# A change to a kernel

A Trainium2 kernel in Tile. Each change is traced through the code before it is run; then its result is given, and at the end why.

## The inputs

From the reference program:

~~~python
D_MODEL = 1024
BATCH = 1
SEQ = 256
DEPTH = 2
GRID_W = 64
CTX_LEN = 256
MIX = 256
N_BRANCH = 4
RET_HEADS = 4
RET_HEAD_DIM = MIX // RET_HEADS
CHUNK = 128
POOL_WINDOWS = (2, 4, 8, 16)
POOL_GROUP = MIX // len(POOL_WINDOWS)
FFT_GROUPS = 4
FFT_GROUP_DIM = MIX // FFT_GROUPS
D_FF = -(-8 * D_MODEL // (3 * 256)) * 256
IN_WIDTH = 9 * MIX + N_BRANCH * D_MODEL
ROPE_BASE = 10000.0
EPS = 1e-6
kernel_name = 'hybrid_retention_conv_fourier_pool_dit_block'
_drawn_inputs = setup_inputs
def setup_inputs(seed: int = 0) -> dict:
    key = jax.random.key(seed)
    ks = jax.random.split(key, 16)
    nrm = lambda k, shape, s: jax.random.normal(k, shape, jnp.float32) * s
    base_decay = jnp.asarray(np.log(2.0 ** (5 + np.arange(RET_HEADS)) - 1.0).astype(np.float32))
    return {
        'x': nrm(ks[0], (BATCH, SEQ, D_MODEL), 1.0),
        'c': nrm(ks[1], (BATCH, D_MODEL), 1.0),
        'ctx': nrm(ks[2], (BATCH, CTX_LEN, D_MODEL), 1.0),
        'c_ctx': nrm(ks[3], (D_MODEL,), 1.0),
        'w_mod': nrm(ks[4], (DEPTH, D_MODEL, 6 * D_MODEL), 0.5 * D_MODEL ** -0.5),
        'b_mod': nrm(ks[5], (DEPTH, 6 * D_MODEL), 0.02),
        'norm_g': 1.0 + nrm(ks[6], (DEPTH, 4, D_MODEL), 0.02),
        'w_in': nrm(ks[7], (DEPTH, D_MODEL, IN_WIDTH), D_MODEL ** -0.5),
        'ret_decay': base_decay[None, None, :] + nrm(ks[8], (DEPTH, 2, RET_HEADS), 0.1),
        'conv_w': nrm(ks[9], (DEPTH, 3, MIX), 3 ** -0.5),
        'pool_w': nrm(ks[10], (DEPTH, len(POOL_WINDOWS), POOL_GROUP, POOL_GROUP), POOL_GROUP ** -0.5),
        'pool_scale': 1.0 + nrm(ks[11], (DEPTH, MIX), 0.02),
        'w_branch': nrm(ks[12], (DEPTH, N_BRANCH, MIX, D_MODEL), MIX ** -0.5),
        'w_o': nrm(ks[13], (DEPTH, D_MODEL, D_MODEL), D_MODEL ** -0.5),
        'ffn_w_up': nrm(ks[14], (DEPTH, D_MODEL, 2 * D_FF), D_MODEL ** -0.5),
        'ffn_w_down': nrm(ks[15], (DEPTH, D_FF, D_MODEL), D_FF ** -0.5),
    }
def setup_inputs(seed=0):
    import zlib
    import numpy as np
    out = dict(_drawn_inputs(seed))
    spreads = {}
    factors = {}
    for name, (base, spread) in spreads.items():
        noise = np.random.default_rng([zlib.crc32(name.encode()), seed]).standard_normal(out[name].shape)
        drawn = base * np.exp(spread * noise) if base else spread * noise
        out[name] = __import__('jax').numpy.asarray(drawn.astype(out[name].dtype))
    for name, factor in factors.items():
        out[name] = (out[name] * factor).astype(out[name].dtype)
    return out
~~~

## The kernel

This version passes the check below. Parts that the changes do not touch are left out, as marked.

~~~python
# ... lines 1 to 4 stand in the diff
from concourse._compat import with_exitstack
F32 = mybir.dt.float32
F32R = mybir.dt.float32r
BF16 = mybir.dt.bfloat16
AF = mybir.ActivationFunctionType
ALU = mybir.AluOpType
AX = mybir.AxisListType
PSUM = bass.MemoryType.PSUM
DRAM = bass.MemoryType.DRAM
P = 128
D = 1024
KC = D // P
SEQ = 256
MIX = 256
HEADS = 4
DH = 64
NBR = 4
DFF = 2816
NF = DFF // P
DEPTH = 2
EPS = 1e-6
LOG2E = 1.4426950408889634
VROW = 528
# ... lines 28 to 38 stand in the diff
    def __init__(self, blocks, fn, free=None, tick=True):
        self.blocks, self.fn, self.tick = blocks, fn, tick
        self.free = blocks if free is None else free
class Weights:
    RAW, RING, AHEAD = 3, 4, 2
# ... lines 44 to 57 stand in the diff
        if old is not None and not (old.hi is not None if old.split else old.done):
            return False
        b.raw = self.rawp.tile([P, 1280], F32, tag="raw", name=f"raw_{b.name}")[:, : b.n]
        self.nc.sync.dma_start(b.raw, b.src)
        self.loaded += 1
        return True
# ... lines 64 to 86 stand in the diff
            while self.loaded < len(self.blocks) and self._load():
# ... lines 88 to 94 stand in the diff
    nc = tc.nc
    def pool(name, bufs=1, stack=ctx, **kw):
        return stack.enter_context(tc.tile_pool(name=name, bufs=bufs, reuse_waits="tile", **kw))
    cst = pool("cst")
    dram = pool("scr", space=DRAM)
    sm = pool("sm", 4)
    md = pool("md")
    hp = pool("hp")
    rawp = pool("rawp", Weights.RAW)
    ring = pool("ring", Weights.RING)
    ps_a = pool("ps_a", 4, space=PSUM)
    ps_b = pool("ps_b", 3, space=PSUM)
    ps_m = pool("ps_m", 1, space=PSUM)
    banks = {"a": ps_a, "b": ps_b, "m": ps_m}
    def bank(tag, name, shape=None):
        t = banks[tag].tile([P, 512], F32, tag=tag, name=name)
        return t if shape is None else cut(t, shape)
    def cut(t, shape):
# ... lines 113 to 121 left out
    def load(pl, shape, src, name, eng=None, **kw):
        t = pl.tile(shape, F32, name=name, **kw)
        (eng or nc.sync).dma_start(t, src)
        return t
    def split(hi, lo, src):
        nc.scalar.activation(hi, src, AF.Copy)
        nc.vector.tensor_tensor(lo, src, hi.bitcast(F32), op=ALU.subtract)
# ... lines 129 to 132 left out
    sides = []
    def tick(n=2):
# ... lines 135 to 141 left out
    ident = load(cst, [P, P], a["c_ident"], "ident", nc.scalar)
# ... lines 143 to 151 left out
    two = cst.tile([P, 2 * PIECE], F32, name="two")
# ... lines 153 to 158 left out
    mods = {}
# ... lines 160 to 174 left out
        return [cst.tile([P, 2, KC], F32, name=f"{n}{l}{g}") for n in ("am", "sh")]
    def mod_cols(l, g, half, tiles, rows):
        pt = bank("b", f"modt{l}{g}{half}", [4, 64])
# ... lines 178 to 180 left out
        am, sh = tiles
        ks = slice(4 * half, 4 * half + 4)
# ... lines 183 to 189 left out
    def mod_end(l, g):
        if g < 2:
            rows = md.tile([P, 512], F32, tag="rows", name="modrows")
            nc.scalar.activation(rows, mods[l, g], AF.Copy)
            yield
            tiles = mod_tiles(l, g)
            for half in range(2):
                mod_cols(l, g, half, tiles, rows)
            mods[l, g] = tiles
        else:
            rows = load(md, [P, 512], a["b_row"][l], "brow", tag="rows")
            gain = load(md, [P, 512], a["g_row"][l], "gain", tag="gain")
            nc.vector.tensor_tensor(rows, mods[l, g], rows, op=ALU.add)
            nc.vector.tensor_tensor(rows, rows, gain, op=ALU.mult)
            nc.sync.dma_start(gscr[l], rows)
            yield
    def mod_steps(l, g):
        res = []
        for k in range(KC):
            bl = [Block(a["w_mod"][l, g, k, h], f"mod{l}{g}{k}{h}", split=False) for h in range(2)]
            def fn(k=k, bl=bl):
                for h in range(2):
                    mod_mm(l, g, k, h, bl[h].raw)
                if k == KC - 1:
                    sides.append(mod_end(l, g))
# ... lines 215 to 221 stand in the diff
    vscr = [dram.tile([DEPTH * HEADS, VROW], F32, name=f"vscr{i}") for i in range(2)]
    kdec = cst.tile([P, DEPTH, 2, 2, HEADS], F32, name="kdec")
    def decays():
        n = 18
        t = lambda name: cst.tile([P, n], F32, name=name)
        neg, mag, e, den, s, s2, pol, lg = (t(x) for x in ("dneg", "dmag", "de", "dden", "ds", "ds2", "dpol", "dlg"))
        nc.vector.tensor_scalar(neg, rd, -1.0, None, op0=ALU.mult)
        nc.vector.tensor_tensor(mag, neg, rd, op=ALU.min)
        nc.vector.tensor_scalar(mag, mag, LOG2E, None, op0=ALU.mult)
        nc.gpsimd.tensor_tensor(e, two[:, :n], mag, op=ALU.pow)
        yield
        nc.vector.tensor_scalar(den, e, 2.0, None, op0=ALU.add)
        nc.vector.reciprocal(den, den)
        nc.vector.tensor_tensor(s, e, den, op=ALU.mult)
        nc.vector.tensor_tensor(s2, s, s, op=ALU.mult)
        nc.vector.tensor_scalar(pol, s2, 1.0 / 19.0, None, op0=ALU.mult)
        for c in (17, 15, 13, 11, 9, 7, 5, 3):
            nc.vector.scalar_tensor_tensor(pol, pol, 1.0 / c, s2, op0=ALU.add, op1=ALU.mult)
        nc.vector.scalar_tensor_tensor(pol, pol, 1.0, s, op0=ALU.add, op1=ALU.mult)
        nc.vector.tensor_scalar(neg, rd, 0.0, None, op0=ALU.min)
        nc.vector.scalar_tensor_tensor(lg, pol, -2.0, neg, op0=ALU.mult, op1=ALU.add)
        nc.vector.tensor_scalar(lg, lg, LOG2E, None, op0=ALU.mult)
# ... lines 244 to 258 left out
        nc.gpsimd.tensor_tensor(v, two, y, op=ALU.pow)
# ... lines 260 to 264 left out
    def square(src, acc):
        junk = sm.tile([P, 512], BF16, tag="junk", name="junk", bufs=1)
        nc.scalar.activation(junk, src, AF.Square, scale=1.0 / 32.0, accum_out=acc)
    def rstd2(ss):
        ms = sm.tile([P, 1], F32, tag="ms", name="ms")
        nc.vector.tensor_scalar(ms, ss[:, 0:1], ss[:, 1:2], EPS, op0=ALU.add, op1=ALU.add)
        r = sm.tile([P, 1], F32, tag="rs", name="rs")
        nc.gpsimd.tensor_tensor(r, ms, mhalf[:, 0:1], op=ALU.pow)
        return r
    def pair(name):
        return sm.tile([P, 2], F32, tag="ss", name=name, bufs=6)
    halves = [slice(0, 512), slice(512, 1024)]
    def modulate(todo, s, am, sh, h):
        sl = slice(s * SEQ, (s + 1) * SEQ)
        fs = []
        for n, (k, src) in enumerate(todo):
            f = sm.tile([P, SEQ], F32, tag="hf", name="hf", bufs=4)
            sc, b = am[:, s, k : k + 1], sh[:, s, k : k + 1]
            if n % 4 == 1:
                nc.scalar.activation(f, src, AF.Identity, scale=sc, bias=b)
            else:
                nc.vector.tensor_scalar(f, src, sc, b, op0=ALU.mult, op1=ALU.add)
            fs.append(f)
        for (k, _), f in zip(todo, fs):
            split(h[0][k][:, sl], h[1][k][:, sl], f)
    def new_h(T, name):
        return [
            [hp.tile([P, T], F32R, tag=f"h{x}{k}", name=f"{name}{x}{k}") for k in range(KC)]
            for x in ("hi", "lo")
# ... lines 294 to 346 stand in the diff
        NT = T // P
        ptag = ["b"]
        outer, early, late = ExitStack(), ExitStack(), ExitStack()
        P_ = {}
        steps = []
        def rt(tag, shape, name, bufs=1):
            n = 1
            for x in shape:
                n *= x
            return cut(P_["t"].tile([P, n], F32, tag=tag, name=name, bufs=bufs), shape)
        def ot(shape, name):
# ... lines 358 to 368 stand in the diff
            vt.extend(rt(f"v{s}", [2, HEADS, DH], f"v{l}{s}") for s in range(2))
            fix["kt"] = rt("kt", [2, MIX], f"kt{l}")
            fix["pw"] = t.tile([P, 2, P], F32, name=f"pw{l}")
            nc.vector.memset(fix["pw"], 0.0)
        def fixed():
            t = P_["t"]
            fix["rope"] = load(t, [P, 2, SEQ], a["c_rope"], f"rope{l}")
            fix["inv"] = load(t, [P, 2, SEQ], a["c_inv"], f"inv{l}")
            fix["fcs"] = load(t, [P, 2 * P], a["c_fd"], f"fcs{l}")
            fix["fcn"] = load(t, [P, 2, 2, SEQ], a["c_fn"], f"fcn{l}")
            for c in range(2):
                for j in range(2):
                    b = slice(j * DH, (j + 1) * DH)
                    nc.sync.dma_start(fix["pw"][b, c, b], a["pool_w"][l, 2 * c + j])
        def proj(blk, name, ks=range(KC), ps=None, cols=slice(0, T)):
            if ps is None:
                ps = bank(ptag[0], name)[:, :T]
            for k in ks:
                sl = slice(k * P, (k + 1) * P)
# ... lines 388 to 407 left out
        def kv_ctx(blks):
            ps = [bank("b", f"kvps{t}") for t in range(2)]
            for k in range(KC):
                sl = slice((k % 2) * 512, (k % 2 + 1) * 512)
                w = blks[k // 2]
                for t in range(2):
                    ts = slice(SEQ + t * P, SEQ + (t + 1) * P)
# ... lines 415 to 419 left out
        def v_step(blks):
            ps = [bank(ptag[0], f"vps{l}{i}", [2, MIX]) for i in range(NT // 2)]
            for t in range(NT):
                ts = slice(t * P, (t + 1) * P)
                for k in range(KC):
                    sl = slice((k % 4) * MIX, (k % 4 + 1) * MIX)
# ... lines 426 to 463 left out
        def retention(c):
# ... lines 465 to 472 left out
            if l == 0:
                pt = bank("a", f"ktp{c}", [2, P])
# ... lines 475 to 498 left out
            st = rt("st", [2 * DH], "st")
            nc.scalar.activation(st, pst, AF.Copy)
            nc.vector.tensor_tensor(qd, qd, qT[:, :SEQ].unsqueeze(1).to_broadcast([P, 2, SEQ]), op=ALU.mult)
            def scores(s):
                sl = slice(s * SEQ, (s + 1) * SEQ)
                am = []
                for j in range(2):
                    pss = bank("a", f"sc{l}{c}{s}{j}", [2, SEQ])
                    for jt in range(2):
                        lo = s * SEQ + jt * P
# ... lines 509 to 515 left out
            def heads(s, am):
                sl = slice(s * SEQ, (s + 1) * SEQ)
                py = bank("a", f"y{l}{c}{s}")[:, :SEQ]
                n = 4 if s == 0 else 2
                for j in range(2):
                    todo = [(vt[s][:, jt, 2 * c + j, :], am[j][:, jt, :]) for jt in range(2)]
# ... lines 522 to 541 left out
            def normed(s, ys, rx):
                pr = bank("a", f"yr{l}{c}{s}")[:, :SEQ]
                for t in range(2):
                    ts = slice(t * P, (t + 1) * P)
# ... lines 546 to 548 left out
                sl = slice(s * SEQ, (s + 1) * SEQ)
                split(br[0][0][c][:, sl], br[0][1][c][:, sl], gy)
            yield
            am = {}
            for s in range(NS - 1, -1, -1):
                am[s] = scores(s)
                yield
                am[s] = heads(s, am[s])
                yield
            rx = {s: variance(s, am[s]) for s in am}
            yield
            for s in am:
                normed(s, am[s], rx[s])
        def fourier(blk, c):
            ps = proj(blk, f"fu{l}{c}")
            u = ot([T], "fu")
            nc.scalar.activation(u, ps, AF.Copy)
            def rest():
                yield
                pf = []
                for s in range(NS):
                    pa = bank("a", f"fa{l}{c}{s}", [2, 2 * P])
# ... lines 571 to 577 stand in the diff
                    pb = bank("a", f"fb{l}{c}{s}")[:, :SEQ]
                    for n in range(4):
                        t, j = n // 2, n % 2
                        nc.tensor.matmul(
                            pb,
                            lhsT=pf[s][:, t, j * P : (j + 1) * P],
                            rhs=fix["fcn"][:, t, j, :],
                            start=(n == 0),
                            stop=(n == 3),
                        )
                    sl = slice(s * SEQ, (s + 1) * SEQ)
                    split(br[2][0][c][:, sl], br[2][1][c][:, sl], pb)
            sides.append(rest())
        PW = SEQ + 16
        def pooling(blk, c):
            ps = proj(blk, f"pu{l}{c}")
            up = ot([NS, PW], "up")
            nc.vector.memset(up[:, :, 0:8], 0.0)
            nc.vector.memset(up[:, :, 8 + SEQ :], 0.0)
            nc.scalar.activation(up[:, :, 8 : 8 + SEQ], ps.rearrange("p (s n) -> p s n", n=SEQ), AF.Copy)
            s2 = ot([NS, PW], "s2")
            nc.vector.tensor_tensor(s2[:, :, 1:PW], up[:, :, 0 : PW - 1], up[:, :, 1:PW], op=ALU.add)
            z = ot([NS, SEQ], "z")
            at = lambda x, r, o: x[r, :, 8 + o : 8 + o + SEQ]
            lo_, hi_ = slice(0, DH), slice(DH, P)
# ... lines 603 to 653 left out
        def add(fn, cb, *args):
# ... lines 655 to 667 left out
        def qkg_steps():
            for c in range(2):
                add(rotated, K + c, False, c)
                add(rotated, Q + c, True, c)
                add(g_step, G + c, c)
        def rest_steps():
            for c in range(2):
                add(fourier, FU + c, c)
            for c in range(2):
                add(pooling, PU + c, c)
            conv_steps()
        steps.append(Step([], begin, tick=False))
        if l == 0:
            v_steps()
            steps.append(Step([], fixed, tick=False))
            qkg_steps()
        else:
            steps.append(Step([], lambda: set_tag("a"), tick=False))
            v_steps()
            steps.append(Step([], fixed, tick=False))
            qkg_steps()
# ... lines 689 to 695 stand in the diff
            sg = P_["m"].tile([P, T], F32, tag="sg", name="sg", bufs=3)
            nc.scalar.activation(sg, ps, AF.Sigmoid)
            pb = bank("b", f"pb{l}{m}{i}")[:, :T]
            for c in range(2):
                sl = slice(1024 + c * P, 1024 + (c + 1) * P)
                mm3(pb, (blk.hi[:, sl], blk.lo[:, sl]), (br[i][0][c], br[i][1][c]), c == 0, c == 1)
            if m not in mg:
                mg[m] = P_["m"].tile([P, T], F32, tag="mg", name="mg")
                nc.vector.tensor_tensor(mg[m], sg, pb, op=ALU.mult)
            else:
                nc.vector.tensor_tensor(sg, sg, pb, op=ALU.mult)
# ... lines 707 to 821 stand in the diff
            if b not in pps:
                pps[b] = bank(tag, f"up{l}{b}")[:, :T]
            for k in range(KC):
                sl = slice(k * P, (k + 1) * P)
                mm3(
                    pps[b][:, cols],
                    (blk.hi[:, sl], blk.lo[:, sl]),
                    (h[0][k][:, cols], h[1][k][:, cols]),
# ... lines 830 to 833 left out
        def up_a(f):
            sg = P_["t"].tile([P, T], F32, tag="sg", name="fsg")
            nc.scalar.activation(sg, pps[f], AF.Sigmoid)
            nc.vector.tensor_tensor(sg, sg, pps[f], op=ALU.mult)
            sgs[f] = sg
        def up_u(f):
            sg, u = sgs.pop(f), pps[NF + f]
            sf = P_["t"].tile([P, SEQ], F32, tag="sf", name="sf")
            nc.vector.tensor_tensor(sf, sg[:, :SEQ], u[:, :SEQ], op=ALU.mult)
            if NS == 2:
                sc = P_["s"].tile([P, SEQ], F32, name=f"sc{f}")
                nc.vector.tensor_tensor(sc, sg[:, SEQ:], u[:, SEQ:], op=ALU.mult)
                sc_.append(sc)
            hi = P_["s"].tile([P, SEQ], F32R, name=f"shi{f}")
            lo = P_["s"].tile([P, SEQ], F32R, name=f"slo{f}")
            split(hi, lo, sf)
            sh_.append(hi)
            sl_.append(lo)
        def up_block(b):
            return Block(a["w_up"][l, b], f"up{l}{b}")
        fs = list(range(NF))
        if NS == 2:
            lat, ctx_ = slice(0, SEQ), slice(SEQ, T)
            first = [(f, b, up_block(b)) for f in fs[:2] for b in (f, NF + f)]
# ... lines 858 to 864 stand in the diff
                    (up_a if b == f else up_u)(f)
# ... lines 866 to 872 stand in the diff
                def fn(f=f, b=b, blk=blk):
# ... lines 874 to 937 stand in the diff
            outer.close()
        return steps, close
    def drain_sides():
        while sides:
            tick()
    def weave(steps, extra, first, last):
        res, extra, n, put = [], list(extra), 0, 0
        total = len(extra)
        for st in steps:
            res.append(st)
            if st.blocks and st.tick:
                n += 1
                while extra and put < total * (n - first) / (last - first):
                    res.append(extra.pop(0))
                    put += 1
        assert not extra
        return res
    h = {}
    def get_h(key, T):
        def fn():
            if key not in h:
                h[key] = new_h(T, f"h{key}")
            return h[key]
        return fn
    first = [
        [Block(a["w_mod"][0, 0, k, half], f"mod00{k}{half}", split=False) for k in range(KC)] for half in range(2)
    ]
    h0 = get_h(0, 512)()
    xn, xt = {}, {}
    def x_load(ts):
        for t in ts:
            src = a["x"] if t < 2 else a["ctx"]
            xn[t] = load(x0, [P, D], src[(t % 2) * P : (t % 2 + 1) * P, :], f"x{t}")
    def x_norm(ts):
        for t in ts:
            ss = pair("ss0")
            for n in range(2):
                square(xn[t][:, halves[n]], ss[:, n : n + 1])
            r = rstd2(ss)
            nc.vector.tensor_scalar(xn[t], xn[t], r[:, 0:1], None, op0=ALU.mult)
    def x_turn(s):
        for k in range(KC):
            pt = bank("a", f"x0t{s}{k}")[:, :SEQ]
            for i, t in enumerate((2 * s, 2 * s + 1)):
                nc.tensor.transpose(pt[:, i * P : (i + 1) * P], xn[t][:, k * P : (k + 1) * P], ident)
            xt[s, k] = x0.tile([P, SEQ], F32, name=f"x0s{s}{k}")
            nc.vector.tensor_copy(xt[s, k], pt)
    steps = []
    tiles = mod_tiles(0, 0)
    def mod_first(half, k):
        mod_mm(0, 0, k, half, first[half][k].raw)
        if k == KC - 1:
            hs = slice(64 * half, 64 * half + 64)
            rows = md.tile([P, 512], F32, tag=("rows", "gain")[half], name="modrows")
            nc.scalar.activation(rows[hs], mods[0, 0][hs], AF.Copy)
            mod_cols(0, 0, half, tiles, rows)
    def hidden0(s, half):
# ... lines 995 to 1022 stand in the diff
    class Later:
        def __init__(self, key):
# ... lines 1025 to 1036 stand in the diff
        for b in st.blocks:
            if id(b) not in had:
# ... lines 1039 to 1047 stand in the diff
        if st.tick:
            tick()
    drain_sides()
    end3()
def _layouts(v):
    import numpy as np
    c = np.ascontiguousarray
    d = {"x": c(v["x"][0]), "ctx": c(v["ctx"][0])}
    d["c_in"] = c(np.stack([v["c"][0].reshape(KC, P).T, v["c_ctx"].reshape(KC, P).T], 1))
    wm = v["w_mod"].reshape(DEPTH, KC, P, 12, 512)[:, :, :, list(MOD_ORDER)]
    wm = wm.reshape(DEPTH, KC, P, 3, 2, 2, 512).transpose(0, 3, 1, 4, 2, 5, 6)
    d["w_mod"] = c(wm).reshape(DEPTH, 3, KC, 2, P, 1024)
    b = v["b_mod"].reshape(DEPTH, 6, KC, P)[:, [0, 1, 3, 4]]
    d["b_col"] = c(b.transpose(3, 0, 1, 2))
    d["g_col"] = c(v["norm_g"][:, [0, 2]].reshape(DEPTH, 2, KC, P).transpose(3, 0, 1, 2))
    rows = v["b_mod"].reshape(DEPTH, 12, 512)[:, [4, 5, 10, 11]]
    d["b_row"] = c(np.repeat(rows, 32, axis=1))
    rows = v["norm_g"][:, [1, 3]].reshape(DEPTH, 4, 512)
    d["g_row"] = c(np.repeat(rows, 32, axis=1))
    wi = v["w_in"].reshape(DEPTH, KC, P, 50, P).transpose(0, 3, 2, 1, 4)
    d["w_in"] = c(wi).reshape(DEPTH, 50, P, 1024)
# ... lines 1069 to 1087 left out
def _constants():
# ... lines 1089 to 1113 left out
    fn = np.stack([np.cos(ph), -np.sin(ph)], 1) / 128.0
# ... lines 1115 to 1121 left out
def kernel(**inputs):
# ... lines 1123 to 1128 left out
    for name, x in feed.items():
        arrays[f"in_{name}"] = x
        args[name] = nc.dram_tensor(f"in_{name}", x.shape, mybir.dt.from_np(x.dtype), kind="ExternalInput").ap()
# ... lines 1132 to 1136 left out
~~~

## The check

Each version is built for the chip and then run in the instruction-level simulator with its race detector on. The run must end, and the outputs must be finite and agree with the reference within bounds. A version can fail by a data race, a semaphore race, a deadlock, NaN or inf, wrong values, a read of memory that it has not written, or a refusal by the build. The simulator fills memory that was never written with NaN and refuses most reads of bytes that still belong to an earlier tile. Tile gives a tile its slot at its first write; tiles of one tag take their slots in the order in which the code first writes them, while other ready work may be reordered; a deadlock over slots is found when the kernel is built. The race detector takes semaphore waits and drains, with what follows from them, as order. Queue order serves between TensorE's matmuls and transposes, except in the row-tile case below; on another engine it does not order a compute instruction's write after an earlier compute instruction's read, whatever the distance. It also counts as data races, when nothing orders them, two engines on one PSUM bank and 32-partition quadrant, reads included; two matmuls from different row tiles of one tiling mode into one bank and quadrant; and two Pool instructions in which different Q7 cores both read or both write the same 16 partitions, the cores being counted from each operand's start partition. A wait on an engine's compute instruction covers its earlier compute instructions. Most reads of SBUF or PSUM bytes last written under another tensor's name are refused, padding included.

## Change 1, to the kernel above

~~~diff
--- before.py
+++ after.py
@@ -1,4 +1,5 @@
 from contextlib import ExitStack
+from functools import partial
 import concourse.bass as bass
 import concourse.tile as tile
 from concourse import mybir
@@ -28,11 +29,10 @@
 PIECE = 33
 MOD_ORDER = (0, 2, 1, 3, 6, 8, 7, 9, 4, 5, 10, 11)
 Q, K, V, G, BG, CG, XV, FU, PU, GATE = 0, 2, 4, 6, 8, 10, 12, 14, 16, 18
-KEEP = (2, 4, 3)
-SPLIT = 8
+KEEP = 4
 class Block:
-    def __init__(self, src, name, n=1024, split=True, pool=None):
-        self.src, self.name, self.n, self.split, self.pool = src, name, n, split, pool
+    def __init__(self, src, name, n=1024, split=True):
+        self.src, self.name, self.n, self.split = src, name, n, split
         self.raw = self.hi = self.lo = None
         self.done = False
 class Step:
@@ -44,14 +44,13 @@
     def __init__(self, nc, raw, ring, blocks):
         self.nc, self.rawp, self.ring = nc, raw, ring
         self.blocks = blocks
-        self.rung = [b for b in blocks if b.split and b.pool is None]
+        self.rung = [b for b in blocks if b.split]
         n = 0
         for i, b in enumerate(blocks):
             b.at, b.nth = i, n
             n += b.split
-        for i, b in enumerate(self.rung):
-            b.turn = i
         self.loaded = self.cut = 0
+        self.ahead, self.upto = self.AHEAD, 0
     def _load(self):
         b = self.blocks[self.loaded]
         old = self.blocks[self.loaded - self.RAW] if self.loaded >= self.RAW else None
@@ -64,23 +63,19 @@
     def _split(self):
         b = self.blocks[self.cut]
         if b.split:
-            if b.pool is None:
-                if b.turn >= self.RING and not self.rung[b.turn - self.RING].done:
-                    return False
-                pool, n, tag = self.ring, 1280, ("hi", "lo")
-            else:
-                pool, n, tag = b.pool(), b.n, ("khi", "klo")
-                if pool is None:
-                    return False
-            b.hi = pool.tile([P, n], F32R, tag=tag[0], name=f"hi_{b.name}")[:, : b.n]
-            b.lo = pool.tile([P, n], F32R, tag=tag[1], name=f"lo_{b.name}")[:, : b.n]
+            if b.nth >= self.RING and not self.rung[b.nth - self.RING].done:
+                return False
+            b.hi = self.ring.tile([P, 1280], F32R, tag="hi", name=f"hi_{b.name}")[:, : b.n]
+            b.lo = self.ring.tile([P, 1280], F32R, tag="lo", name=f"lo_{b.name}")[:, : b.n]
             self.nc.scalar.activation(b.hi, b.raw, AF.Copy)
             self.nc.vector.tensor_tensor(b.lo, b.raw, b.hi.bitcast(F32), op=ALU.subtract)
         self.cut += 1
         return True
     def _due(self, upto):
-        return self.blocks[self.cut].nth <= self.blocks[upto].nth + self.AHEAD
-    def pump(self, upto):
+        b = self.blocks[self.cut]
+        return not b.split or b.nth <= self.blocks[upto].nth + self.ahead
+    def pump(self, blocks):
+        upto = self.upto = max([self.upto] + [b.at for b in blocks])
         more = True
         while more:
             more = False
@@ -88,7 +83,7 @@
                 more = True
             while self.cut < self.loaded and self._due(upto) and self._split():
                 more = True
-        assert self.cut > upto, (self.cut, upto)
+        assert not blocks or self.cut > upto, (self.cut, upto)
 @with_exitstack
 def kernel_body(ctx: ExitStack, tc: tile.TileContext, a: dict, out: bass.AP):
     ctx.enter_context(tc.manual_schedule())
@@ -215,7 +210,7 @@
             res.append(Step(bl, fn, tick=False))
         return res
     def gate_row(pl, l, which, s):
-        t = pl.tile([P, 2, 512], F32, tag="grow", name=f"grow{l}{which}{s}", bufs=1)
+        t = pl.tile([P, 2, 512], F32, tag="grow", name=f"grow{l}{which}{s}", bufs=2)
         row = gscr[l, 64 * which + s : 64 * which + s + 1, :]
         nc.sync.dma_start(t, bass.AP(row.tensor, row.offset, [[0, P], [32 * 512, 2], [1, 512]]))
         return t.rearrange("p a b -> p (a b)")
@@ -294,53 +289,85 @@
         ]
     xs = {}
     right = {}
-    def chain(l, which, s, acc, ptag, h):
-        gp = right["g"]
-        grow = gate_row(gp, l, which, s)
-        ts = (2 * s, 2 * s + 1)
-        last = l == DEPTH - 1 and which == 1
-        big = lambda name: gp.tile([P, 1024], F32, tag="big", name=name)
-        prod, rs = {}, {}
-        for t in ts:
-            prod[t], ss = big(f"prod{t}"), pair("ss")
+    class Chain:
+        def __init__(self, l, which, s, acc, ptag, hnext):
+            self.l, self.which, self.s, self.acc, self.ptag, self.hnext = l, which, s, acc, ptag, hnext
+            self.ts = (2 * s, 2 * s + 1)
+            self.last = l == DEPTH - 1 and which == 1
+            self.prod, self.rs, self.grow = {}, {}, None
+        def load(self):
+            self.grow = gate_row(right["g"], self.l, self.which, self.s)
+        def one(self, t):
+            acc = self.acc[t]
+            self.prod[t] = right["g"].tile([P, 1024], F32, tag="big", name=f"prod{t}")
+            ss = pair("ss")
             for n in range(2):
-                square(acc[t][n], ss[:, n : n + 1])
-                nc.vector.tensor_tensor(prod[t][:, halves[n]], acc[t][n], grow[:, halves[n]], op=ALU.mult)
-            rs[t] = rstd2(ss)
-            yield
-        xn = {}
-        for t in ts:
+                square(acc[n], ss[:, n : n + 1])
+                nc.vector.tensor_tensor(self.prod[t][:, halves[n]], acc[n], self.grow[:, halves[n]], op=ALU.mult)
+            self.rs[t] = rstd2(ss)
+        def two(self, t):
             ss = pair("ss2")
             for n in range(2):
                 x = xs[t][:, halves[n]]
                 nc.vector.scalar_tensor_tensor(
-                    x, prod[t][:, halves[n]], rs[t][:, 0:1], x, op0=ALU.mult, op1=ALU.add
+                    x, self.prod[t][:, halves[n]], self.rs[t][:, 0:1], x, op0=ALU.mult, op1=ALU.add
                 )
-                if last:
+                if self.last:
                     nc.sync.dma_start(out[t * P : (t + 1) * P, halves[n]], x)
                 else:
                     square(x, ss[:, n : n + 1])
-            if last:
-                continue
-            r = rstd2(ss)
-            xn[t] = prod[t]
-            nc.vector.tensor_scalar(xn[t], xs[t], r[:, 0:1], None, op0=ALU.mult)
-            yield
-        if last:
-            return
-        am, sh = mods[l, 1] if which == 0 else mods[l + 1, 0]
-        for k0 in range(0, KC, 2):
+            if not self.last:
+                r = rstd2(ss)
+                nc.vector.tensor_scalar(self.prod[t], xs[t], r[:, 0:1], None, op0=ALU.mult)
+        def turn(self, k0):
+            l, which, s = self.l, self.which, self.s
+            am, sh = mods[l, 1] if which == 0 else mods[l + 1, 0]
             todo = []
             for k in (k0, k0 + 1):
-                pt = bank(ptag, f"xt{l}{which}{s}{k}")[:, :SEQ]
-                for i, t in enumerate(ts):
-                    nc.tensor.transpose(pt[:, i * P : (i + 1) * P], xn[t][:, k * P : (k + 1) * P], ident)
+                pt = bank(self.ptag, f"xt{l}{which}{s}{k}")[:, :SEQ]
+                for i, t in enumerate(self.ts):
+                    nc.tensor.transpose(
+                        pt[:, i * P : (i + 1) * P], self.prod[t][:, k * P : (k + 1) * P], ident
+                    )
                 todo.append((k, pt))
-            modulate(todo, s, am, sh, h)
+            modulate(todo, s, am, sh, self.hnext())
+        def first(self, t):
+            self.one(t)
             yield
-    def drain(g):
-        for _ in g:
-            pass
+            self.two(t)
+        def turns(self):
+            yield
+            yield
+            for k0 in range(0, KC, 2):
+                self.turn(k0)
+                yield
+    ACC = {0: "aa", 1: "aa", 2: "bb", 3: "bm"}
+    def doer(steps):
+        def do(*fns):
+            steps.append(Step([], lambda: [f() for f in fns], tick=False))
+        return do
+    def tail(steps, bl, fn, nt, chains, eager, before=None):
+        do = doer(steps)
+        n = len(bl) - KEEP
+        for k, b in enumerate(bl[:n]):
+            if before:
+                do(partial(before, k))
+            steps.append(Step([b], partial(fn, b, k, range(nt)), tick=False))
+        if before:
+            do(*[partial(before, k) for k in range(n, len(bl))])
+        for t in range(nt):
+            for k in range(n, len(bl)):
+                b = bl[k]
+                st = Step([b] if t == 0 else [], partial(fn, b, k, (t,)), tick=nt == 4)
+                st.free = [b] if t == nt - 1 else []
+                steps.append(st)
+            c = chains[t // 2]
+            if t in eager:
+                do(partial(c.one, t), partial(c.two, t))
+            else:
+                do(partial(sides.append, c.first(t)))
+                if t % 2 == 1:
+                    do(partial(sides.append, c.turns()))
     def mixer(l, h, hnext):
         T = 512 if l == 0 else 256
         NS = T // SEQ
@@ -358,11 +385,12 @@
             return cut(P_["o"].tile([P, T + 32], F32, tag="o", name=name), shape)
         br, fix = [], {}
         vt = []
+        do, at = doer(steps), partial
         def begin():
             bp = pool(f"br{l}", stack=outer)
             P_["m"] = pool(f"mg{l}", 2, stack=outer)
             P_["t"] = pool(f"rt{l}", stack=early)
-            P_["o"] = pool(f"op{l}", 5, stack=early)
+            P_["o"] = pool(f"op{l}", 5 if l == 0 else 4, stack=early)
             for i in range(NBR):
                 br.append([[bp.tile([P, T], F32R, name=f"br{l}{i}{c}{x}") for c in range(2)] for x in range(2)])
             t = P_["t"]
@@ -571,7 +599,7 @@
                     for t in range(2):
                         lo = s * SEQ + t * P
                         nc.tensor.matmul(pa[:, t, :], lhsT=u[:, lo : lo + P], rhs=fix["fcs"], start=True, stop=True)
-                    pf.append(ot([2, 2 * P], "pf") if NS == 2 else rt("pf", [2, 2 * P], "pf", 2))
+                    pf.append(ot([2, 2 * P], "pf") if NS == 2 else rt("pf", [2, 2 * P], "pf"))
                     nc.scalar.activation(pf[s], pa, AF.Copy)
                 yield
                 for s in range(NS):
@@ -689,7 +717,7 @@
             steps.append(Step([], lambda: (drain_sides(), set_tag("b")), tick=False))
             add_many(kv_ctx, [Block(a["w_kv"][i], f"kv{i}") for i in range(4)])
         rest_steps()
-        mg, merged, mgc = {}, {}, {}
+        mg, merged = {}, {}
         acc = {}
         def gate(blk, m, i):
             ps = proj(blk, f"gate{l}{m}{i}")
@@ -707,115 +735,53 @@
                 nc.vector.tensor_tensor(mg[m], mg[m], sg, op=ALU.add)
         def close_early():
             early.close()
-            P_["l"] = pool(f"lt{l}", 2, stack=late)
+            P_["l"] = pool(f"lt{l}", stack=late)
             if l == 0:
                 xp = pool("xp", side="right")
                 right["g"] = pool("gp", 2, side="right")
                 for t in range(4):
                     src = a["x"] if t < 2 else a["ctx"]
                     xs[t] = load(xp, [P, D], src[(t % 2) * P : (t % 2 + 1) * P, :], f"xr{t}")
-            P_["k"] = pool(f"kp{l}", KEEP[l], stack=late)
         def merge(m):
-            if NS == 2:
-                mgc[m] = P_["l"].tile([P, SEQ], F32, tag=f"mgc{m}", name=f"mgc{m}", bufs=1)
-                nc.scalar.activation(mgc[m], mg[m][:, SEQ:], AF.Copy)
-            n = 2 if l == 0 else KEEP[1]
-            mh = P_["l"].tile([P, SEQ], F32R, tag="mh", name="mh", bufs=n)
-            ml = P_["l"].tile([P, SEQ], F32R, tag="ml", name="ml", bufs=n)
-            split(mh, ml, mg.pop(m)[:, :SEQ])
-            merged[m] = (mh, ml)
-        cmerged = {}
-        def wo(blk, m, ts, base, tag, src=merged):
+            parts = [P_["l"].tile([P, T], F32R, name=f"m{x}{l}{m}") for x in ("h", "l")]
+            split(*parts, mg.pop(m))
+            merged[m] = parts
+        def wo(blk, m, ts):
             for t in ts:
                 if t not in acc:
-                    tags = tag if isinstance(tag, str) else tag[t % 2]
-                    acc[t] = [bank(tags[n], f"wo{l}{t}{n}") for n in range(2)]
-                sl = slice((t - base) * P, (t - base + 1) * P)
-                st = [x[:, sl] for x in src[m]]
+                    acc[t] = [bank(ACC[t][n], f"wo{l}{t}{n}") for n in range(2)]
+                st = [x[:, t * P : (t + 1) * P] for x in merged[m]]
                 for n in range(2):
                     mm3(acc[t][n], st, (blk.hi[:, halves[n]], blk.lo[:, halves[n]]), m == 0, m == KC - 1)
-        order = [(m, i) for m in range(KC) for i in (1, 3, 2, 0)]
-        if l == 1:
-            order = [(0, 1), (0, 3), (0, 2), (1, 1), (1, 3), (1, 2), (0, 0), (1, 0)] + order[8:]
-        def wo_block(m, name, hold):
-            return Block(a["w_o"][l, m], f"{name}{l}{m}", pool=(lambda: P_.get("k")) if hold else None)
-        def start_chain(s, tag):
-            def fn():
-                sides.append(chain(l, 0, s, acc, tag, hnext()))
-            return Step([], fn, tick=False)
-        def held(which, ks, ts, base, tag):
-            bl = [wo_block(k, which, True) for k in ks]
-            for t in ts:
-                for b, k in zip(bl, ks):
-                    st = Step([b] if t == ts[0] else [], lambda b=b, k=k, t=t: wo(b, k, (t,), base, tag))
-                    st.free = [b] if t == ts[-1] else []
-                    steps.append(st)
-        def lat_wo(m):
-            b = wo_block(m, "wo", False)
-            steps.append(Step([b], lambda: wo(b, m, (0, 1), 0, "aa")))
+        chains = [Chain(l, 0, s, acc, "ab"[s] if NS == 2 else "b", hnext) for s in range(NS)]
         order = [(0, 1), (0, 3), (0, 2), (1, 1), (1, 3), (1, 2), (0, 0), (1, 0)]
         order += [(m, i) for m in range(2, KC) for i in (1, 3, 2, 0)]
-        seen, due = {}, []
+        seen = {}
         for m, i in order:
             b = Block(a["w_gate"][l, m, i], f"gt{l}{m}{i}", 1280)
             steps.append(Step([b], lambda b=b, m=m, i=i: gate(b, m, i)))
-            if due and due[0][1] == 0:
-                lat_wo(due.pop(0)[0])
-            due = [(x, n - 1) for x, n in due]
             seen[m] = seen.get(m, 0) + 1
-            if seen[m] < NBR:
-                continue
-            if m == 0:
-                steps.append(Step([], close_early, tick=False))
-            steps.append(Step([], lambda m=m: merge(m), tick=False))
-            if l == 0 or m < KC - KEEP[1]:
-                due.append((m, 1))
-        if NS == 1:
-            assert not due
-            held("wo", list(range(KC - KEEP[1], KC)), (0, 1), 0, "aa")
-            steps.append(start_chain(0, "b"))
-        else:
-            assert [x for x, _ in due] == [KC - 1]
-            def ctx_split(k):
-                hi = P_["l"].tile([P, SEQ], F32R, tag="chi", name="chi", bufs=2)
-                lo = P_["l"].tile([P, SEQ], F32R, tag="clo", name="clo", bufs=2)
-                split(hi, lo, mgc[k])
-                cmerged[k] = (hi, lo)
-            def wo_ctx(b, k, ts):
-                wo(b, k, ts, 2, ("bb", "bm"), cmerged)
-            steps.append(Step([], lambda: ctx_split(0), tick=False))
-            n = KC - KEEP[0]
-            for k in range(n):
-                b = wo_block(k, "woc", False)
-                steps.append(Step([], lambda k=k: ctx_split(k + 1), tick=False))
-                steps.append(Step([b], lambda b=b, k=k: wo_ctx(b, k, (2, 3))))
-                if k == 0:
-                    lat_wo(KC - 1)
-                    steps.append(start_chain(0, "a"))
-            bl = [wo_block(k, "woc", True) for k in range(n, KC)]
-            for t in (2, 3):
-                for i, b in enumerate(bl):
-                    if t == 2 and i + 1 < len(bl):
-                        steps.append(Step([], lambda k=n + i + 1: ctx_split(k), tick=False))
-                    st = Step([b] if t == 2 else [], lambda b=b, k=n + i, t=t: wo_ctx(b, k, (t,)))
-                    st.free = [b] if t == 3 else []
-                    steps.append(st)
-            steps.append(start_chain(1, "b"))
+            if seen[m] == NBR:
+                if m == 0:
+                    do(close_early)
+                do(at(merge, m))
+        do(*[c.load for c in chains])
+        bl = [Block(a["w_o"][l, m], f"wo{l}{m}") for m in range(KC)]
+        tail(steps, bl, lambda b, m, ts: wo(b, m, ts), NT, chains, (2, 3) if l == 0 else (0, 1))
         def close():
             late.close()
             outer.close()
-        return steps, close
-    def ffn(l, h, hnext, before):
+        return steps, close, chains
+    def ffn(l, h, hnext, before, chains):
         T = 512 if l == 0 else 256
         NS = T // SEQ
         outer, early, late = ExitStack(), ExitStack(), ExitStack()
         P_ = {}
         sh_, sl_, sc_ = [], [], []
         steps = []
+        do, at = doer(steps), partial
         def begin():
             P_["s"] = pool(f"s{l}", stack=outer)
-            if l == DEPTH - 1:
-                P_["k"] = pool(f"fk{l}", KEEP[2], stack=outer)
             P_["t"] = pool(f"ft{l}", 2, stack=early)
         pps = {}
         def up_mm(blk, b, cols, tag):
@@ -858,7 +824,10 @@
             for n, (f, b, blk) in enumerate(first):
                 tag = "a"
                 steps.append(Step([blk], lambda blk=blk, b=b, tag=tag: up_mm(blk, b, lat, tag), free=[]))
-            steps.append(Step([], lambda: (drain_sides(), before(), begin()), tick=False))
+                if n == 2:
+                    do(at(chains[1].turn, 0))
+            do(*[at(chains[1].turn, k0) for k0 in range(2, KC, 2)])
+            do(before, begin)
             for f, b, blk in first:
                 def fn(f=f, b=b, blk=blk):
                     up_mm(blk, b, ctx_, None)
@@ -866,7 +835,8 @@
                 steps.append(Step([], fn, free=[blk]))
             fs = fs[2:]
         else:
-            steps.append(Step([], lambda: (drain_sides(), before(), begin()), tick=False))
+            do(*[at(chains[0].turn, k0) for k0 in range(0, KC, 2)])
+            do(before, begin)
         for f in fs:
             for b in (f, NF + f):
                 blk = up_block(b)
@@ -874,64 +844,31 @@
                     up_mm(blk, b, slice(0, T), "b")
                     (up_a if b == f else up_u)(f)
                 steps.append(Step([blk], fn))
-        acc = {}
-        tags = {0: "aa", 1: "aa", 2: "bb", 3: "bm"}
-        csplit = {}
+        acc, csplit = {}, {}
         def ctx_split(k):
             hi = P_["c"].tile([P, SEQ], F32R, tag="chi", name="chi")
             lo = P_["c"].tile([P, SEQ], F32R, tag="clo", name="clo")
             split(hi, lo, sc_[k])
             csplit[k] = (hi, lo)
         def down(blk, k, ts):
-            part = {}
             for t in ts:
                 if t not in acc:
-                    acc[t] = [bank(tags[t][n], f"dn{l}{t}{n}") for n in range(2)]
-                s = t // 2
-                if s == 0:
-                    part[0] = (sh_[k], sl_[k])
-                else:
-                    part[1] = csplit[k]
-                st = [x[:, (t % 2) * P : (t % 2 + 1) * P] for x in part[s]]
+                    acc[t] = [bank(ACC[t][n], f"dn{l}{t}{n}") for n in range(2)]
+                if t == 2 and k not in csplit:
+                    ctx_split(k)
+                part = (sh_[k], sl_[k]) if t < 2 else csplit[k]
+                st = [x[:, (t % 2) * P : (t % 2 + 1) * P] for x in part]
                 for n in range(2):
                     mm3(acc[t][n], st, (blk.hi[:, halves[n]], blk.lo[:, halves[n]]), k == 0, k == NF - 1)
-        def down_block(k, pl=None):
-            return Block(a["w_down"][l, k], f"dn{l}{k}", pool=pl)
         def mid():
             early.close()
-            P_["c"] = pool(f"fc{l}", 3, stack=late)
-        def start_chain(s, tag):
-            def fn():
-                hn = hnext() if hnext else None
-                sides.append(chain(l, 1, s, acc, tag, hn))
-            return Step([], fn, tick=False)
+            P_["c"] = pool(f"fc{l}", KEEP, stack=late)
+        ends = [Chain(l, 1, s, acc, "ab"[s], hnext) for s in range(NS)]
+        do(*[c.load for c in ends])
         if NS == 2:
-            steps.append(Step([], mid, tick=False))
-        if NS == 2:
-            for k in range(NF - SPLIT):
-                blk = down_block(k)
-                steps.append(Step([], lambda k=k: ctx_split(k), tick=False))
-                steps.append(Step([blk], lambda blk=blk, k=k: down(blk, k, (0, 1, 2, 3))))
-            for s in range(2):
-                for k in range(NF - SPLIT, NF):
-                    blk = down_block(k)
-                    if s == 1 and k == NF - SPLIT:
-                        steps.append(Step([], lambda k=k: ctx_split(k), tick=False))
-                    if s == 1 and k + 1 < NF:
-                        steps.append(Step([], lambda k=k: ctx_split(k + 1), tick=False))
-                    steps.append(Step([blk], lambda blk=blk, k=k, s=s: down(blk, k, (2 * s, 2 * s + 1))))
-                steps.append(start_chain(s, "ab"[s]))
-        else:
-            for k in range(NF - KEEP[2]):
-                blk = down_block(k)
-                steps.append(Step([blk], lambda blk=blk, k=k: down(blk, k, (0, 1))))
-            kept = [(k, down_block(k, lambda: P_.get("k"))) for k in range(NF - KEEP[2], NF)]
-            for t in range(2):
-                for k, blk in kept:
-                    steps.append(
-                        Step([blk] if t == 0 else [], lambda blk=blk, k=k, t=t: down(blk, k, (t,)), free=[blk] if t else [])
-                    )
-            steps.append(start_chain(0, "b"))
+            do(mid)
+        bl = [Block(a["w_down"][l, k], f"dn{l}{k}") for k in range(NF)]
+        tail(steps, bl, down, T // P, ends, () if l == 0 else (0, 1), ctx_split if NS == 2 else None)
         def close():
             late.close()
             early.close()
@@ -995,28 +932,34 @@
         modulate([(k, xt[s, k]) for k in range(4 * half, 4 * half + 4)], s, *tiles, h0)
     decay = decays()
     plan = {
+        (0, 0): [lambda: x_norm((0, 1))],
         (0, 2): [lambda: next(decay)],
-        (0, 4): [lambda: x_load((0, 1)), lambda: next(decay)],
-        (1, 0): [lambda: x_norm((0, 1))],
-        (1, 1): [lambda: x_turn(0)],
-        (1, 2): [lambda: hidden0(0, 0), lambda: x_load((2, 3))],
-        (1, 6): [lambda: x_norm((2, 3)), lambda: next(decay)],
-        (1, 7): [lambda: x_turn(1), lambda: hidden0(1, 0)],
+        (0, 3): [lambda: x_load((2, 3)), lambda: x_turn(0), lambda: next(decay)],
+        (0, 7): [lambda: x_norm((2, 3)), lambda: next(decay)],
+        (1, 0): [lambda: x_turn(1)],
+        (1, 1): [lambda: hidden0(0, 0), lambda: hidden0(1, 0)],
     }
+    x_load((0, 1))
     for half in range(2):
         for k in range(KC):
             def fn(half=half, k=k):
+                mod_first(half, k)
                 for f in plan.get((half, k), []):
                     f()
-                mod_first(half, k)
             steps.append(Step([first[half][k]], fn, tick=False))
+    def cut_to(n):
+        weights.ahead = n
+        weights.pump([])
     def started():
-        for s in range(2):
-            hidden0(s, 1)
+        cut_to(0)
+        hidden0(0, 1)
+        cut_to(1)
+        hidden0(1, 1)
+        cut_to(Weights.AHEAD)
         sides.append(decay)
         start.close()
     steps.append(Step([], started, tick=False))
-    mix0, end0 = mixer(0, h0, get_h("m0", 512))
+    mix0, end0, ch0 = mixer(0, h0, get_h("m0", 512))
     steps += weave(mix0, mod_steps(0, 1) + mod_steps(0, 2) + mod_steps(1, 0), 4, 52)
     ff0_h = get_h("m0", 512)
     parts = {}
@@ -1025,12 +968,12 @@
             self.key = key
         def __getitem__(self, i):
             return h[self.key][i]
-    ff0, end1 = ffn(0, Later("m0"), get_h("f0", 512), end0)
+    ff0, end1 = ffn(0, Later("m0"), get_h("f0", 512), end0, ch0)
     steps += weave(ff0, mod_steps(1, 1) + mod_steps(1, 2), 5, 42)
-    mix1, end2 = mixer(1, Later("f0"), get_h("m1", 256))
+    mix1, end2, ch1 = mixer(1, Later("f0"), get_h("m1", 256))
     mix1.insert(0, Step([], end1, tick=False))
     steps += mix1
-    ff1, end3 = ffn(1, Later("m1"), None, end2)
+    ff1, end3 = ffn(1, Later("m1"), None, end2, ch1)
     steps += ff1
     blocks, had = [], set()
     for st in steps:
@@ -1039,9 +982,9 @@
                 had.add(id(b))
                 blocks.append(b)
     weights = Weights(nc, rawp, ring, blocks)
+    weights.ahead = -1
     for st in steps:
-        if st.blocks:
-            weights.pump(max(b.at for b in st.blocks))
+        weights.pump(st.blocks)
         st.fn()
         for b in st.free:
             b.done = True
~~~

### Trace

1. Hunks in order.
- `KEEP = 4`; `Block` loses `pool`, so every split block uses ring tags `hi`/`lo` (4 slots).
- `Weights`: `ahead`, `upto`, new `_due`; `pump` runs at every step.
- `gate_row`: tag `grow` gets 2 slots.
- `chain` becomes `Chain` (`load`, `one`, `two`, `turn`, `first`, `turns`); `ACC` gives bank tags; `tail` orders the output matmuls.
- `op1` pool 5 to 4 slots; `pf` 2 slots to 1.
- `merge` writes [P, T] hi/lo tiles for every m; `kp`, `mgc`, `woc` go.
- `ffn`: direct `turn` calls replace `drain_sides()`; `fc` has 4 slots; `fk` goes; `tail` again.
- Start: new `plan`, `cut_to`, `weights.ahead = -1`.

2. Does `pump` meet its assertion? The 16 `first` blocks are unsplit, so `_due` is true. Block 3 loads when block 0 is `done`, which holds from step 1 on. In `started`, `upto` is the last unsplit block, nth 0: `cut_to(0)` cuts nth 0, `cut_to(1)` nth 1, then `ahead` is 2 again.
Tail: held blocks 4..7 fill the ring. Block 4 needs `rung[0].done`, set at k=0; block 7 needs block 3, done. The next split needs block 4, freed at t = nt-1, before the next block step. Ring writes therefore follow the reads of the slot's earlier owner.

3. Start plan. `x_load((0, 1))` precedes `x_norm((0, 1))` at (0,0); `x_turn(0)` at (0,3); `x_load((2, 3))` at (0,3), `x_norm` at (0,7), `x_turn(1)` at (1,0). `hidden0(s, 0)` at (1,1) reads columns written by `mod_cols` at (0,7); `hidden0(s, 1)` follows (1,7). `next(decay)` is still called three times. Each read has its writer earlier.

4. Is `grow` read from written `gscr`? `mod_end(l, 2)` is queued inside the weave, and its `dma_start(gscr[l], rows)` runs at the first tick. Layer 0: the weave ends at ticked block 52; the mixer has the earlier blocks plus 32 gates, so gate ticks follow before `c.load`. Layer 1 is written during `ff0`. Slots: mixer 0 takes two; the `ends` loads reuse them after `one` has read both. Closed.

5. Mixer 0 tail, banks. `wo` holds a: 4 (t=0, 1), b: 3 and m: 1 (t=2, 3). `m` is free, as `mod_end(1, 0)` is queued by block 52. `tick` has default `n=2`; its body is left out, and it is taken as one advance each of at most two queued generators.
t=0: four ticks, then `first(0)` is queued. t=1 ticks: `one(0)`, `two(0)`. Then `first(1)`, `turns` are queued. t=2 gives 6 advances: `one(1)`, `two(1)`, two empty yields, and two turns; t=3 gives the other two turns. With `two(1)` needing two advances and `turn(0)` three, `prod[1]` is normed first. Turns take `a` banks freed by `one(0)`, `one(1)`.
`big` has 2 slots. The eager `one(2)` after t=2 writes `prod2` into the slot of `prod0`, whose last reader is `turn(6)`. Under round-robin, advances go first(1), turns, first(1), turns, then four turns: exactly 8. In first-in order the count is also 2+2+4 = 8. `turn(6)` is issued at the second tick of t=3, after `one(2)`, whose write into the slot waits for its transposes. It fits.

6. FFN 0 start. Three `up_mm` on tag `a`, `chains[1].turn(0)` on tag `b`, the fourth on `a`, turns 2, 4, 6. `two(2)`, `two(3)` ran eagerly. The ctx columns of `h` are written before `up_mm(blk, b, ctx_, None)`. The first block needs `rung` block 4 of `wo`, freed at t=3. Four `first` blocks fill the ring. Closed.

7. FFN 0 tail. n = 18. `before(k)` splits each k; then 18..21 fill the 4 `fc` slots, 18 reusing the slot of 14, already read. `if t == 2 and k not in csplit` never fires. `eager` is `()`.
t=1 ticks: `first(0)`. t=2 ticks: 6 advances as in step 5, so chain 0 finishes in t=3. After t=2, `first(2)` is queued; t=3 ticks run `one(2)`, `two(2)`. After t=3, `first(3)` and `turns` of `ends[1]` are queued, and the ffn steps end.

8. What runs next? `mix1.insert(0, Step([], end1, tick=False))`, then `begin`, `set_tag("a")`, `v_steps()`. `end1` closes `late`, `early`, `outer`; the chains use `right["g"]`, `xs`, `sm`, `hp` and banks, which stay open. `v_step` for l=1 has NT=2 and reads latent columns of `h["f0"]`, written by chain 0 in step 7. The ctx columns are read by `kv_ctx`, behind `drain_sides(), set_tag("b")`. Meanwhile projections use `a`, and the ctx turns use `b`, free after `one(2)`, `one(3)`. `prod3` reuses the slot of `prod1`, whose turns are done. No cycle appears.

9. Do the ctx turns rewrite `h` tiles safely? `hnext()` for key "f0" is first called in chain 0's `turn(0)`; each tag `h{x}{k}` has one slot, owned by "m0", whose last reads are the up matmuls, all issued before the down tail. For "m0", the owner `h0` was last read by the gates. Closed.

10. Layer 1. Ticks are off in the tail (nt=2); `one`, `two` run eagerly. `prod0`, `prod1` reuse slots freed by the drain. `chains[0].turn` runs before the up blocks, on `b`, free after the gates. In the last FFN, `last` stores both halves of `xs[t]` for t=0, 1, and `turn` is never called, so `hnext=None` is unused. Is anything left in `sides` when `before()` closes the mixer without a drain? Retention and pooling sides must end by `close_early` already; nothing is queued later.

11. Fewer slots in layer 1. `pf` with 1 slot: c=0 is advanced to its `fb` matmuls before c=1 reaches stage 1. With several sides queued, c=0 stays ahead of c=1, so the read precedes the rewrite. `op1` with 4 slots: pooling shows `up`, `s2`, `z` live, and lines 603 to 653, which hold the remaining `ot` calls, are left out. The live count cannot be formed.

12. Space. Late phase of layer 0, per partition: `lt0` becomes 16 × 2048 = 32768 bytes. Removed: `mgc` 8192, `mh`/`ml` 4096, `chi`/`clo` 4096, `kp0` 2 × 2 × 4096 = 16384, total 32768. `grow` adds 4096 from then on. Layer 1 early phase: `op1` saves 288 × 4 = 1152, `pf` saves 2048; net growth 896 bytes. In FFN 0, `fc` grows 2048 after `ft` closes. The totals cannot be formed from the printed lines; growth is at most about 6 KiB.

13. Weighing. No printed line gives a fault certain on every schedule. The riskiest new access is `prod2` taking the slot of `prod0`; its write waits for the transposes of `turn(6)`. Remaining risks are a slot deadlock there or in `op1`, and a space refusal from `grow`. The forecast is a pass.

Verdict before the run: it passes the check (chance of passing: 57 in 100).

### Result

The version deadlocked.

~~~text
DeadlockException: Deadlock detected!
Tile wo031_3136 (needed by I-3140, InstMatmult from kernel.py::125) is waiting for a slot of tag 'm' of pool 'ps_m' (bufs=1); all of that tag's slots are held by modps10_2516.
Tile hi_wo04_3173 (needed by I-3175, InstActivation from kernel.py::70) is waiting for a slot of tag 'hi' of pool 'ring' (bufs=4); all of that tag's slots are held by hi_wo00_3005, hi_wo01_3091, hi_wo02_3095, hi_wo03_3143.
Tile raw_mod1071_3177 (needed by I-3178, InstDMACopy from kernel.py::60) is waiting for a slot of tag 'raw' of pool 'rawp' (bufs=3); all of that tag's slots are held by raw_mod1070_3147, raw_wo04_3099, raw_wo05_3101.
If the tiles on a line above must be live at the same time, raise bufs= for their tag or give some of them another tag.
  line 1076, in kernel: with tile.TileContext(nc) as tc:
~~~

## Trying a fix

`wo031_3136` is `acc[3][1]`. `tail` passes `range(nt)` for the first four `wo` blocks, so block 0 already takes the only slot of `m`. `modps10_2516` holds it until `mod_end(1, 0)` copies it, but `raw_mod1071_3177`, needed by the last `w_mod` step, is still waiting. `weave(..., 4, 52)` places extra 24 only at n = 51, since 24 × (n - 4) / 48 must exceed 23. Likely 49 ticked blocks end with the gates (v_steps is left out); the new `tick=False` on wo blocks 0 to 3 then puts n = 51 at block 5, matching `raw_wo05` behind `raw_wo04`. Step 5 wrongly took block 52 as earlier. All eight (1, 0) steps and both advances must precede the tail. Moving only those eight keeps the earlier placement. In FFN 0 the last extra is at n = 40 of 44 blocks, so it stands.

~~~diff
--- before.py
+++ after.py
@@ -961,5 +961,6 @@
     steps.append(Step([], started, tick=False))
     mix0, end0, ch0 = mixer(0, h0, get_h("m0", 512))
-    steps += weave(mix0, mod_steps(0, 1) + mod_steps(0, 2) + mod_steps(1, 0), 4, 52)
+    mix0 = weave(mix0, mod_steps(0, 1) + mod_steps(0, 2), 4, 36)
+    steps += weave(mix0, mod_steps(1, 0), 36, 48)
     ff0_h = get_h("m0", 512)
     parts = {}
~~~

The first sixteen extras stay at their old counts. The last eight follow n = 37, 38, 40, 41, 43, 44, 46 and 47, at most one step of two raw blocks per gate. Ticks 48 and 49 give four advances at most, one each to `mod_end(1, 0)`, which needs two, so `m` and its `b` bank are free before the output matmuls. The patch adds no tile. Risks are the left-out `tick`, the count of 49, and hidden faults in the four slots of `op1` or in SBUF space. Chance of passing: 66 in 100.

The patched version passed the check.

The pass bears out that the (1, 0) steps now end before the tail. The patch cures the fault (not run on a chip), only spacing the last eight woven steps more tightly. "already takes the only slot" is false: block 0 asks for it and waits. "give four advances" rests on `tick`, and 49 on `v_steps`, both left out. Raising `bufs` of `ps_m` is closed, as 4 + 3 + 1 fills the eight PSUM banks.

## Why change 1 failed

The rule comes from the code: `weave` counts only steps with `st.blocks and st.tick`, and the use of a one-slot tag's tile must end before its next tile is first written. Before the change, the ticked `lat_wo` steps among the gates carried the count past 51 before any `"bm"` accumulator opened. The change removed them.

On a chip. The build stops while the instructions are being ordered, so no program exists and nothing reaches a chip.

The trace in hindsight. Step 5 went wrong: "`m` is free, as `mod_end(1, 0)` is queued by block 52." It assumed that this count falls among the gates and never counted. `GATE` is 18, so at one block or more per step at most 18 ticked steps precede the 32 gates: at most 50, one short of what the last extra needs.

Step 4 holds the same false picture: "the weave ends at ticked block 52", "so gate ticks follow". Its conclusion on `gscr` survives, since `mod_steps(0, 2)` ends at n=35, among the gates. Step 13 then ranked `prod2` as the riskiest access; the patched version keeps that reuse and passes. Its opening claim, "No printed line gives a fault certain on every schedule", was also false: the `4, 52` of `weave`, the `tick=False` of the first `tail` steps and `ACC[3] = "bm"`, written in the diff as `3: "bm"`, are all printed, and they decide the case.

To carry over. When a change removes steps or turns off their `tick` in a list that `weave` fills by count, recount where the last woven step lands. Confirm that, where the woven work holds every slot of a tag (here the one slot of `m`), the code ends its use of a slot before it first writes the next tile of that tag.
